# A change to a kernel

A Trainium2 kernel in raw Bass. Each change is traced through the code before it is run; then its result is given, and at the end why.

## The inputs

From the reference program:

~~~python
D_MODEL = 1024
BATCH = 1
SEQ = 512
DEPTH = 1
A_HEADS = 8
A_KV_HEADS = 2
A_HEAD_DIM = 64
WINDOW = 128
BLOCK = 128
N_BUCKETS = 32
MAX_DISTANCE = 128
B_HEADS = 4
B_KEY_DIM = 64
B_VAL_DIM = 128
B_RANK = 16
GATE_TAU = 16.0
CHUNK = 64
N_GROUPS = 4
EXPERTS_PER_GROUP = 8
TOP_K = 2
D_EXPERT = 256
EPS = 1e-6
NEG_INF = -1e30
IN_SPLITS = (
    A_HEADS * A_HEAD_DIM,
    A_KV_HEADS * A_HEAD_DIM,
    A_KV_HEADS * A_HEAD_DIM,
    B_HEADS * B_KEY_DIM,
    B_HEADS * B_KEY_DIM,
    B_HEADS * B_VAL_DIM,
    B_HEADS * B_VAL_DIM,
    B_RANK,
    D_MODEL,
    D_MODEL,
)
IN_WIDTH = sum(IN_SPLITS)
kernel_name = "hybrid_swa_gla_hier_moe_encoder"
_drawn_inputs = setup_inputs
def setup_inputs(seed: int = 0) -> dict:
    key = jax.random.key(seed)
    ks = jax.random.split(key, 22)
    f32 = jnp.float32
    def nrm(k, shape, scale):
        return jax.random.normal(k, shape, f32) * scale
    bk = B_HEADS * B_KEY_DIM
    return {
        "x": nrm(ks[0], (BATCH, SEQ, D_MODEL), 1.0),
        "w_in": nrm(ks[1], (DEPTH, D_MODEL, IN_WIDTH), D_MODEL ** -0.5),
        "rel_bias": nrm(ks[2], (N_BUCKETS, A_HEADS), 0.5),
        "attn_sink": nrm(ks[3], (DEPTH, A_HEADS), 0.5),
        "gla_wr_fwd": nrm(ks[4], (DEPTH, B_RANK, bk), B_RANK ** -0.5),
        "gla_br_fwd": nrm(ks[5], (DEPTH, bk), 0.1),
        "gla_wr_bwd": nrm(ks[6], (DEPTH, B_RANK, bk), B_RANK ** -0.5),
        "gla_br_bwd": nrm(ks[7], (DEPTH, bk), 0.1),
        "gla_norm": 1.0 + nrm(ks[8], (DEPTH, B_VAL_DIM), 0.01),
        "w_branch_a": nrm(ks[9], (DEPTH, A_HEADS * A_HEAD_DIM, D_MODEL), (A_HEADS * A_HEAD_DIM) ** -0.5),
        "w_branch_b": nrm(ks[10], (DEPTH, B_HEADS * B_VAL_DIM, D_MODEL), (B_HEADS * B_VAL_DIM) ** -0.5),
        "w_out": nrm(ks[11], (DEPTH, D_MODEL, D_MODEL), D_MODEL ** -0.5),
        "norm_mix": 1.0 + nrm(ks[12], (DEPTH, D_MODEL), 0.01),
        "norm_ffn": 1.0 + nrm(ks[13], (DEPTH, D_MODEL), 0.01),
        "router_group_w": nrm(ks[14], (DEPTH, D_MODEL, N_GROUPS), D_MODEL ** -0.5),
        "router_group_b": nrm(ks[15], (DEPTH, N_GROUPS), 0.01),
        "router_expert_w": nrm(ks[16], (DEPTH, D_MODEL, N_GROUPS * EXPERTS_PER_GROUP), D_MODEL ** -0.5),
        "router_expert_b": nrm(ks[17], (DEPTH, N_GROUPS * EXPERTS_PER_GROUP), 0.01),
        "expert_w_gate": nrm(ks[18], (DEPTH, N_GROUPS, EXPERTS_PER_GROUP, D_MODEL, D_EXPERT), D_MODEL ** -0.5),
        "expert_w_up": nrm(ks[19], (DEPTH, N_GROUPS, EXPERTS_PER_GROUP, D_MODEL, D_EXPERT), D_MODEL ** -0.5),
        "expert_w_down": nrm(ks[20], (DEPTH, N_GROUPS, EXPERTS_PER_GROUP, D_EXPERT, D_MODEL), D_EXPERT ** -0.5),
        "norm_final": 1.0 + nrm(ks[21], (D_MODEL,), 0.01),
    }
def setup_inputs(seed=0):
    import zlib
    import numpy as np
    out = dict(_drawn_inputs(seed))
    spreads = {}
    factors = {'attn_sink': 28.272,
     'gla_br_bwd': 2.861,
     'gla_norm': 17.917,
     'router_group_b': 44.267,
     'router_expert_b': 14.642,
     'norm_final': 30.056,
     'rel_bias': 2.855,
     'norm_ffn': 4.923}
    for name, (base, spread) in spreads.items():
        noise = np.random.default_rng([zlib.crc32(name.encode()), seed]).standard_normal(out[name].shape)
        drawn = base * np.exp(spread * noise) if base else spread * noise
        out[name] = __import__('jax').numpy.asarray(drawn.astype(out[name].dtype))
    for name, factor in factors.items():
        out[name] = (out[name] * factor).astype(out[name].dtype)
    return out
~~~

## The kernel

This version passes the check below. Parts that the changes do not touch are left out, as marked.

~~~python
import math
from contextlib import ExitStack
import numpy as np
import concourse.bass as bass
from concourse import mybir
F32 = mybir.dt.float32
F32R = mybir.dt.float32r
BF16 = mybir.dt.bfloat16
I32 = mybir.dt.int32
U32 = mybir.dt.uint32
ALU = mybir.AluOpType
ACT = mybir.ActivationFunctionType
AX = mybir.AxisListType.X
P = 128
SEQ = 512
D = 1024
NT = SEQ // P
KC = D // P
HEADS, DH = 8, 64
GRP = 4
BKT = 32
MAXD = 128
BAND = 3 * P
GH, GK, GV, RANK = 4, 64, 128, 16
CHUNK = 64
NCH = SEQ // CHUNK
# ... lines 27 to 37 left out
R_AT = BG_AT + GH * GV
NGRP = 4
# ... lines 40 to 46 left out
CONST = {}
# ... lines 48 to 90 left out
def hybrid_encoder(nc, x, w_in, rel_bias, attn_sink, wr_f, br_f, wr_b, br_b, gla_norm, w_a, w_b, w_out,
# ... lines 92 to 95 left out
    v_dram = nc.dram_tensor("bias_by_distance", (HEADS, 512), F32).ap()
    ctx = ExitStack()
    with ctx:
# ... lines 99 to 103 left out
        K = {n: cst[:, a:b] for n, (a, b) in CONST.items()}
        rw = sb("rw", [P, KC, NG + EXPERTS])
        rb = sb("rb", [P, NG + EXPERTS])
        sink = sb("sink", [P, HEADS])
        gn = sb("gn", [P, GV])
# ... lines 109 to 113 left out
        dec = sb("dec", [P, GH, NCH])
# ... lines 115 to 117 left out
        rs = sb("rs", [P, 8, NT])
# ... lines 119 to 129 left out
        def place_at(at, name, width, dt=F32):
            with ExitStack() as gap:
                if at:
                    gap.enter_context(nc.sbuf_tensor(f"below_{name}", [P, at], F32))
                return gap.enter_context(nc.sbuf_tensor(name, [P, width], dt))
# ... lines 135 to 137 left out
        YA = XL + KC * 512
        TOK = YA + 2 * GRP * 512
        REST = TOK + NT * TOKW
        def v3(t, n):
            return t[:, :].rearrange("p (c n) -> p c n", n=n)
        xh, xl = (v3(place_at(a_, n_, KC * 512, F32R), 512) for a_, n_ in ((XH, "x_high"), (XL, "x_low")))
# ... lines 144 to 150 stand in the diff
        at_ += GRP * 512
        kT = place_at(at_, "kT", 512)
        at_ += 512
        bias = v3(place_at(at_, "bias", HEADS * BAND), BAND)
        at_ += HEADS * BAND
        startup = place_at(at_, "startup", 2048)
        s_sb = v3(place_at(at_, "s_sb", 2 * BAND), BAND)
        at_ += 2 * BAND
# ... lines 159 to 164 stand in the diff
        at_ += 4 * JOBW
        RAW1 = at_
        raw1 = place_at(at_, "w1", 4 * JOBW // 2)
        END1 = at_ + 4 * JOBW // 2
        onehot, maskrow = startup[0:BKT, 0:512], startup[0:HEADS, 512:1024]
        relb, vrow = startup[0:BKT, 1700:1700 + HEADS], startup[0:HEADS, 1024:1536]
        g8 = startup[0:KC, 1536:1536 + P]
        at_ = REST
        qdT = v3(place_at(at_, "qdT", GH * 512), 512)
        at_ += GH * 512
        la = v3(place_at(at_, "la", NT * 512), 512)
# ... lines 176 to 180 left out
        kend = v3(place_at(at_, "kend", NT * 512), 512)
        kend_f = kend.rearrange("p t n -> p (t n)")
        at_ += NT * 512
        S_all = v3(place_at(at_, "S_all", NT * 512), 512)
        S_f = S_all.rearrange("p t n -> p (t n)")
        at_ += NT * 512
        kiT = v3(place_at(at_, "kiT", 2 * 512), 512)
        at_ += 2 * 512
        st = v3(place_at(at_, "states", NCH * 512), 512)
        at_ += NCH * 512
# ... lines 191 to 193 left out
        mg = v3(place_at(at_, "merged", KC * 512), 512)
        at_ += KC * 512
        YB = at_
        ybh, ybl = (v3(place_at(at_ + i_ * 2048, n_, 2048, F32R), 512) for i_, n_ in enumerate(("yb_high", "yb_low")))
        at_ += 4096
        RING2 = at_
        wh2, wl2 = (v3(place_at(at_ + i_ * 2048, n_, 2048, F32R), 1024) for i_, n_ in enumerate(("w2_high", "w2_low")))
        at_ += 4096
        raw2 = v3(place_at(at_, "w2", 2048), 1024)
        at_ += 2048
        at_ = max(at_, END1)
        wr = place_at(at_, "wr", 512)[0:RANK + 1, :]
        sigB = [sigB0, place_at(at_, "sig1", 512)]
        rT = e12_f[:, 3 * 512:4 * 512]
        lnbuf = kend
        mgh, mgl = (v3(place_at(a_, n_, KC * 512, F32R), 512) for a_, n_ in ((XH, "merged_high"), (XL, "merged_low")))
        hn_st = v3(place_at(MG, "hn_st", NT * D), D)
        gffn = place_at(YA + 2 * WSLOT, "gffn", D)[:, :]
        x2 = v3(place_at(YB, "x2", NT * D), D)
        hnT = v3(place_at(0, "hnT", KC * 512), 512)
# ... lines 214 to 233 left out
        bank = [ctx.enter_context(nc.psum_tensor(f"bank{i}", [P, 512], F32)) for i in range(8)]
# ... lines 235 to 268 left out
        units = []
        for side in range(2):
            for jj in range(KC // 2):
                units += [("gate", side, 2 * jj), ("gate", side, 2 * jj + 1), ("branch", side, jj)]
        NF = len(units)
        units += [("out", 0, c) for c in range(KC)]
        landed, total = [], [0, 0]
        for u, what in enumerate(units):
# ... lines 277 to 282 left out
        def unit_used(eng, u):
            kind, side, j = units[u]
            if kind == "gate":
                eng.wait_ge(s["gate_done"], KC * side + j + 1)
            elif kind == "branch":
# ... lines 288 to 300 left out
        items = [(b, kv * GRP + g) for b in range(NT) for kv in range(2) for g in range(GRP)]
        NI = len(items)
        TOK_STEPS = {(5 * k) // 2 + 1: k for k in range(3 * NT)}
        SPLITS = {2: 10, 4: 11, 13: 12, 15: 13}
        LOOP = NI + 8
        FB, TB, SCB = (5, 6), (4, 0), (7, 1)
# ... lines 307 to 315 stand in the diff
            def small_loads():
                wr_v = wr[0:RANK, :].rearrange("r (h d k) -> r d h k", h=GH, d=2)
                br_v = wr[RANK:RANK + 1, :].rearrange("r (h d k) -> r d h k", h=GH, d=2)
# ... lines 319 to 330 left out
            for t in range(NT):
                sp.dma_start(x_in[:, t, :], x[t * P:(t + 1) * P, :]).then_inc(s[f"x_in{t}"], 16)
                if t == 0:
                    sp.dma_start(K["ident"], c_mat[:, 0:P]).then_inc(s["ident_in"], 16)
            sp.dma_start(cst[:, P:], c_mat[:, P:]).then_inc(s["const_in"], 16)
            for k in range(2 * len(jobs)):
                if k == 4:
                    small_loads()
                what, cs = jobs[k // 2], slice(4 * (k % 2), 4 * (k % 2) + 4)
# ... lines 340 to 350 left out
            def load_unit(u):
                kind, side, j = units[u]
                if u >= 2:
                    sp.wait_ge(s["lo2_done"], u - 1)
# ... lines 355 to 358 left out
                elif kind == "out":
                    sp.dma_start(dst, w_out[j * P:(j + 1) * P, :]).then_inc(to, 16)
                elif side == 0:
                    d4 = dst.rearrange("p (c n) -> p c n", c=4)
                    for kv in range(2):
                        rows = w_a[kv * GRP * DH:(kv + 1) * GRP * DH, 256 * j:256 * (j + 1)]
# ... lines 365 to 400 left out
            sp.wait_ge(s["wo_done"], 2 * NT)
# ... lines 402 to 434 left out
        def _(pool):
            roots = [0]
            nc.gpsimd.memset(half[:], -0.5).then_inc(s["mean_done"], 1)
            def inverse_root(dst, sums, n):
                nc.gpsimd.tensor_scalar(dst, sums, 1.0 / n, EPS, ALU.mult, ALU.add).then_inc(s["mean_done"], 1)
# ... lines 440 to 444 left out
                inverse_root(rstd[:, t:t + 1], ss[:, t:t + 1], D).then_inc(s["rstd_done"], 1)
            pool.wait_ge(s["vrow_done"], 1)
            pool.dma_start(v_dram, vrow).then_inc(s["v_out"], 16)
# ... lines 448 to 453 stand in the diff
                    v = kend[:, b, :].rearrange("p (h d k) -> p h d k", h=GH, d=2)[:, :, d, :]
                    kk = tok[:, b, BK_AT:BV_AT].rearrange("p (h k) -> p h k", h=GH)
                    ins = nc.gpsimd.tensor_tensor(v, v, kk, ALU.mult)
                ins.then_inc(s["kend_done"], 1)
            for b in range(NT):
                pool.wait_ge(s["o_sq"], b + 1)
                inverse_root(ors[:, b, :], oss[:, b, :], GV).then_inc(s["o_rs"], 1)
# ... lines 461 to 521 left out
        def _(pe):
            mm = nc.tensor.matmul
            def tr(out_, in_):
                n = in_.shape[0]
                return nc.tensor.transpose(out_, in_, K["ident"][0:n, 0:n])
            THREE = ((0, 0), (0, 1), (1, 0))
            def product(out_, stat, mov, first, last):
                for q_, (a_, b_) in enumerate(THREE):
                    ins_ = mm(out_, stat[a_], mov[b_], start=first and q_ == 0, stop=last and q_ == 2)
                return ins_
# ... lines 532 to 542 left out
            for J in range(2):
# ... lines 544 to 556 left out
                if J == 0:
                    pe.wait_ge(s["const_in"], 16)
                    pe.wait_ge(s["onehot_in"], 48)
                    mm(bank[5][0:HEADS, :], relb, onehot, start=True, stop=True).then_inc(s["v_done"], 1)
            pe.wait_ge(s["lo_done"], 6)
            for c in range(KC):
# ... lines 563 to 579 stand in the diff
                    if t == 0 and c % 4 == 0:
                        pe.wait_ge(s["lo_done"], 2 * J + c // 4 + 1)
                    ts = slice(t * P, (t + 1) * P)
                    ins = product(bank[5 + n % 2][:, 0:GW], (xh[:, c, ts], xl[:, c, ts]),
                                  [job_view(w, J)[:, c, :] for w in (wh1, wl1)], c == 0, c == KC - 1)
# ... lines 585 to 590 stand in the diff
                kv = h // GRP
                if i < 2:
                    pe.wait_ge(s["qk_out"], 5)
                else:
                    pe.wait_ge(s["mx_done"], i - 1)
                mm(bank[i % 2][:, 0:P * len(kb)], qT[kv * DH:(kv + 1) * DH, h % GRP, b * P:(b + 1) * P],
# ... lines 597 to 605 left out
            def values(b):
                kb = key_blocks(b)
                pe.wait_ge(s["ptT_out"], 2 * GRP * (b + 1))
# ... lines 609 to 612 left out
                for k, j in enumerate(kb):
                    for kv in range(2):
                        ins = mm(bank[4][kv * DH:(kv + 1) * DH, :], tok[:, j, V_AT + kv * DH:V_AT + (kv + 1) * DH],
                                 pT[:, kv, k, :], start=(k == 0), stop=(k == len(kb) - 1), skip_group_check=True)
                ins.then_inc(s["pv_done"], 1)
            def gate_or_branch(u):
                kind, side, j = units[u]
                pe.wait_ge(s["lo2_done"], u + 1)
                if u == 0:
                    pe.wait_ge(s["tok_out"], NGRP * NT)
                if kind == "gate":
                    m = KC * side + j
                    if m >= 2:
                        pe.wait_ge(s["mul_done"], m - 1)
                    for c in range(KC):
                        ws = [w[:, u % 2, c * P:(c + 1) * P] for w in (wh2, wl2)]
                        ins_ = product(bank[FB[j % 2]][:, :], ws, (xh[:, c, :], xl[:, c, :]), c == 0, c == KC - 1)
                    ins_.then_inc(s["gate_done"], 1)
                else:
# ... lines 632 to 634 left out
                    for o in range(2):
                        pe.wait_ge(s["sig_done"], KC * side + 2 * j + o + 1)
                        for c in range(4):
                            ws = [w[:, u % 2, c * 256 + o * P:c * 256 + (o + 1) * P] for w in (wh2, wl2)]
                            ins_ = product(bank[FB[o]][:, :], ws, [y_[:, c, :] for y_ in ys], c == 0, c == 3)
                        ins_.then_inc(s["br_done"], 1)
            for i in range(LOOP):
                if i < NI:
# ... lines 643 to 651 left out
            pe.wait_ge(s["mx_done"], NI)
            pe.wait_ge(s["ptT_out"], NI)
            pe.wait_ge(s["ya_out"], NT)
            pe.wait_ge(s["small_in"], 160)
            def turn_r():
                for b in range(NT):
                    ins_ = tr(bank[4][0:RANK, b * P:(b + 1) * P], tok[:, b, R_AT:R_AT + RANK])
                ins_.then_inc(s["rt_done"], 1)
            def low_rank(b):
# ... lines 661 to 664 left out
                mm(bank[2 + b % 2][:, :], rT[0:RANK + 1, b * P:(b + 1) * P], wr, start=True, stop=True).then_inc(s["z_done"], 1)
            def whole_decay():
                pe.wait_ge(s["la_done"], NT + 1)
                for b in range(NT):
                    for h in range(GH):
                        at = (h * NT + b) * 2
                        ins_ = mm(bank[TB[1]][:, at:at + 2], la[:, b, h * P:(h + 1) * P], K["ind"], start=True, stop=True)
                ins_.then_inc(s["dk_done"], 1)
            def heads(ap, d):
                return ap.rearrange("p (h d k) -> p h d k", h=GH, d=2)[:, :, d, :]
            def cum(b):
# ... lines 676 to 694 left out
            def scores(b):
# ... lines 696 to 704 left out
            def updates(b):
# ... lines 706 to 708 left out
                else:
                    pe.wait_ge(s["u_out"], 2 * b)
                for c in range(2):
                    rows = slice(c * CHUNK, (c + 1) * CHUNK)
                    for h in range(GH):
                        ins = mm(bank[2 + c][:, h * GV:(h + 1) * GV], kend[rows, b, h * P:(h + 1) * P],
                                 tok[rows, b, BV_AT + h * GV:BV_AT + (h + 1) * GV], start=True, stop=True)
                    ins.then_inc(s["u_done"], 1)
            def outputs(b):
                pe.wait_ge(s["sc_out"], 2 * (b + 1))
                if b == 0:
                    pe.wait_ge(s["st_done"], 1)
# ... lines 721 to 725 left out
                for h in range(GH):
                    cols = slice(h * GV, (h + 1) * GV)
                    mm(o[:, cols], S_all[:, b, h * P:(h + 1) * P], tok[:, b, BV_AT + h * GV:BV_AT + (h + 1) * GV],
                       start=True, stop=False, skip_group_check=True)
                    for c in range(2):
                        ins = mm(o[c * CHUNK:(c + 1) * CHUNK, cols],
                                 qdT[:, h, b * P + c * CHUNK:b * P + (c + 1) * CHUNK],
                                 st[:, 2 * b + c, cols], start=False, stop=(c == 1), skip_group_check=True)
# ... lines 734 to 743 left out
            for name, i in PLAN:
                if name == "rt":
                    turn_r()
                elif name == "F":
                    gate_or_branch(i)
                elif name == "z":
                    low_rank(i)
                elif name == "dk":
                    whole_decay()
                elif name == "cum":
                    cum(i)
                elif name == "turn":
                    turn_qk(i)
                elif name == "scores":
                    scores(i)
                elif name == "upd":
                    updates(i)
                elif name == "out":
# ... lines 762 to 768 stand in the diff
                               [w[:, (NF + c) % 2, ns] for w in (wh2, wl2)], c == 0, c == KC - 1)
# ... lines 770 to 781 stand in the diff
                pe.wait_ge(s["hn_done"], t + 1)
                for c in range(KC):
                    ins = tr(bank[2 * t + c // 4][:, (c % 4) * P:(c % 4 + 1) * P], hn_st[:, t, c * P:(c + 1) * P])
                    if c % 4 == 3:
                        ins.then_inc(s["hT_done"], 1)
            def route(t):
                pe.wait_ge(s["hnT_outA"], t + 1)
                pe.wait_ge(s["hnT_outD"], t + 1)
                for c in range(KC):
                    ins = mm(bank[2 * t][:, 0:NG + EXPERTS], hnT[:, c, t * P:(t + 1) * P], rw[:, c, :],
# ... lines 792 to 800 left out
            for t in range(NT):
                for u in range(t + 1):
                    ins = mm(bank[7][:, t * EXPERTS:(t + 1) * EXPERTS], (beforeb if u == t else onesb)[:, :], selb[:, u, :],
                             start=(u == 0), stop=(u == t))
            ins.then_inc(s["rank_done"], 1)
            for u in range(NT):
                ins = mm(bank[5][0:1, 0:EXPERTS], onesb[:, 0:1], selb[:, u, :], start=(u == 0), stop=(u == NT - 1),
                         skip_group_check=True)
            ins.then_inc(s["cnt_done"], 1)
            for k in range(2 * NT):
                pe.wait_ge(s["hot_done"], k + 1)
                ins = mm(bank[4][:, 0:P], hot[:, k, 0, :], hot[:, k, 1, :], start=(k == 0), stop=(k == 2 * NT - 1))
# ... lines 813 to 820 left out
            def gate_up(n, slot, loads):
# ... lines 822 to 824 left out
                for m in range(2):
                    pe.wait_ge(m_in[slot][m], 32 * loads)
                    for c in range(KC):
                        for e in range(2):
                            ins = mm(bank[2][e * SLOTS:(e + 1) * SLOTS, m * FE:(m + 1) * FE], xgT[:, c, e * SLOTS:(e + 1) * SLOTS],
# ... lines 830 to 879 left out
        def _(act):
            A = nc.scalar.activation
# ... lines 882 to 896 left out
            def split_high(k):
# ... lines 898 to 901 left out
                if J >= 5:
                    act.wait_ge(s["tokp_done"], NT * (J - 4))
                for raw, h, _ in half_pieces(k):
                    ins_ = A(h, raw, ACT.Copy)
                ins_.then_inc(s["hi_done"], 1)
# ... lines 907 to 915 left out
            for g in range(GRP):
# ... lines 917 to 920 left out
                A(qT[:, g, :], bank[g][:, :], ACT.Copy, scale=DH ** -0.5).then_inc(s["qk_out"], 1)
            act.wait_ge(s["w_used"], 3)
            A(kT[:], bank[4][:, :], ACT.Copy).then_inc(s["qk_out"], 1)
            split_high(8)
            split_high(9)
            def tok_evac(n):
                g, t = TOK_ORDER[n // NT], n % NT
                act.wait_ge(s["tokp_done"], n + 1)
# ... lines 929 to 933 left out
            def exps(i):
# ... lines 935 to 942 left out
                A(esk[:, i % 2:i % 2 + 1], sink[:, h:h + 1], ACT.Exp, bias=nmx[:, i % 2:i % 2 + 1])
                A(p_sb[:, i % 2, 0:n], s_sb[:, i % 2, 0:n], ACT.Exp, bias=nmx[:, i % 2:i % 2 + 1],
                  accum_out=den[:, i % 2:i % 2 + 1]).then_inc(s["exp_done"], 1)
            def pT_evac(i):
                nk = len(key_blocks(items[i][0]))
                act.wait_ge(s["pt_done"], i + 1)
                if i >= 2 * GRP and i % (2 * GRP) == 0:
                    act.wait_ge(s["pv_done"], i // (2 * GRP))
                A(pT[:, i // GRP % 2, 0:nk, (i % GRP) * P:(i % GRP + 1) * P],
                  bank[2 + i % 2][:, 0:nk * P].rearrange("p (k n) -> p k n", k=nk), ACT.Copy).then_inc(s["ptT_out"], 1)
            def ya_evac(b):
                act.wait_ge(s["pv_done"], b + 1)
                A(yah[:, :, b * P:(b + 1) * P], bank[4][:, :].rearrange("p (g n) -> p g n", g=GRP), ACT.Copy
                  ).then_inc(s["ya_hi"], 1)
            def split_high2(u):
                act.wait_ge(raw2_in[u % 2], landed[u])
                if u >= 2:
                    unit_used(act, u - 2)
                A(wh2[:, u % 2, :], raw2[:, u % 2, :], ACT.Copy).then_inc(s["hi2_done"], 1)
            def gate_sigmoid(side, j):
                m = KC * side + j
                act.wait_ge(s["gate_done"], m + 1)
                if side == 1 and j >= 2:
                    act.wait_ge(s["merged"], j - 1)
                A(sigB[j % 2][:, :] if side else mg[:, j, :], bank[FB[j % 2]][:, :], ACT.Sigmoid).then_inc(s["sig_done"], 1)
            for i in range(LOOP):
                if i in SPLITS:
                    split_high(SPLITS[i])
                if i == 27:
                    act.wait_ge(s["lo_done"], 2 * len(jobs))
# ... lines 973 to 981 stand in the diff
                    pT_evac(i - 2)
                if i in TOK_STEPS:
                    tok_evac(NT + TOK_STEPS[i])
                if i >= 7 and (i - 7) % (2 * GRP) == GRP and (i - 7) // (2 * GRP) < NT:
# ... lines 986 to 992 stand in the diff
                A(lnbuf[:, b, :], bank[2 + b % 2][:, :], ACT.Abs).then_inc(s["abs_done"], 1)
                if b == NT - 1:
                    act.wait_ge(s["abs_done"], NT)
                    n_ = step(A(lnbuf, lnbuf, ACT.Exp, scale=-1.0))
                    act.wait_ge(s["act_step"], n_)
                    A(lnbuf, lnbuf, ACT.Ln, bias=1.0).then_inc(s["ln_done"], 1)
            def decays():
                act.wait_ge(s["dk_done"], 1)
                A(dec[:].rearrange("p h n -> p (h n)"), bank[TB[1]][:, 0:GH * NCH], ACT.Exp).then_inc(s["dec_done"], 1)
# ... lines 1002 to 1008 left out
            def qk_evac(b):
                act.wait_ge(s["gt_done"], 2 * b + 1)
                A(qdT[:, :, b * P:(b + 1) * P], bank[TB[0]][:, :].rearrange("p (h n) -> p h n", h=GH), ACT.Copy,
                  scale=GK ** -0.5).then_inc(s["gt_out"], 1)
# ... lines 1013 to 1016 left out
            def u_evac(b):
                for c in range(2):
                    n = 2 * b + c
                    act.wait_ge(s["u_done"], n + 1)
                    if n < NCH - 1:
                        ins = A(st[0:GK, n + 1, :], bank[2 + c][0:GK, :], ACT.Copy)
                    if n > 0:
                        ins = A(st[GK:P, n - 1, :], bank[2 + c][GK:P, :], ACT.Copy)
                    ins.then_inc(s["u_out"], 1)
            def silu_gate():
                act.wait_ge(s["tok_out"], NGRP * NT)
                g_all = tok[:, :, BG_AT:BG_AT + GH * GV]
                A(g_all, g_all, ACT.Silu).then_inc(s["silu_done"], 1)
            def squares(b):
                act.wait_ge(s["o_done"], b + 1)
                for h in range(GH):
                    ins_ = A(la[:, b, h * GV:(h + 1) * GV], bank[TB[b % 2]][:, h * GV:(h + 1) * GV], ACT.Square,
                             accum_out=oss[:, b, h:h + 1])
                ins_.then_inc(s["o_sq"], 1)
# ... lines 1036 to 1087 left out
            A(rs[:, 6, :], rs[:, 6, :], ACT.Exp).then_inc(s["rexp_done"], 1)
# ... lines 1089 to 1134 left out
        def _(dve):
# ... lines 1136 to 1141 left out
            def link(ins):
                dve.wait_ge(s["dve_step"], step(ins))
            def bc(ap, n):
                return ap.unsqueeze(len(ap.shape)).to_broadcast(list(ap.shape) + [n])
            def squares(t):
                dve.wait_ge(s[f"x_in{t}"], 16)
                V.tensor_tensor_reduce(junk_d[:, :], x_in[:, t, :], x_in[:, t, :], 1.0, 0.0, ALU.mult, ALU.add,
                                       ss[:, t:t + 1]).then_inc(s["ssD_done"], 1)
                dve.wait_ge(s["ssD_done"], t // 2 + 1)
            def scaled(t):
                dve.wait_ge(s["rstd_done"], t + 1)
                V.tensor_scalar(x_in[:, t, :], x_in[:, t, :], rstd[:, t:t + 1], None, ALU.mult).then_inc(s["xn_done"], 1)
# ... lines 1154 to 1159 left out
            def split_low(k):
                dve.wait_ge(s["hi_done"], k + 1)
                for raw, h, l in half_pieces(k):
                    ins_ = V.tensor_tensor(l, raw, h.bitcast(F32), ALU.subtract)
                ins_.then_inc(s["lo_done"], 1)
            for k in range(2):
                split_low(k)
            dve.wait_ge(s["gcol_done"], 1)
            for c in range(KC):
                dve.wait_ge(s["xh_done"], c + 1)
                V.scalar_tensor_tensor(out=xl[:, c, :], in0=bank[c][:, :], scalar=gcol[:, c:c + 1],
                                       in1=xh[:, c, :].bitcast(F32), op0=ALU.mult, op1=ALU.subtract).then_inc(s["xl_done"], 1)
            for k in range(2, 4):
                split_low(k)
            dve.wait_ge(s["v_done"], 1)
# ... lines 1175 to 1186 stand in the diff
            V.tensor_copy(beforeb[:], K["before"]).then_inc(s["cb_done"], 1)
            V.tensor_copy(onesb[:], K["ones"]).then_inc(s["cb_done"], 1)
            def maxima(i):
                b, h = items[i]
# ... lines 1191 to 1193 left out
                if i == 0:
                    dve.wait_ge(s["small_in"], 160)
                    dve.wait_ge(s["bias_done"], HEADS)
                if i >= 2:
                    dve.wait_ge(s["exp_done"], i - 1)
                V.tensor_tensor_reduce(s_sb[:, i % 2, 0:n], bank[i % 2][:, 0:n], bias[:, h, at:at + n], 1.0,
                                       sink[:, h:h + 1], ALU.add, ALU.max, mx[:, i % 2:i % 2 + 1]).then_inc(s["mx_done"], 1)
                dve.wait_ge(s["mx_done"], i + 1)
                V.tensor_scalar(nmx[:, i % 2:i % 2 + 1], mx[:, i % 2:i % 2 + 1], -1.0, None, ALU.mult).then_inc(s["nmx_done"], 1)
            def normalise(i):
                n = P * len(key_blocks(items[i][0]))
                j = i % 2
                dve.wait_ge(s["exp_done"], i + 1)
                link(V.tensor_tensor(den[:, j:j + 1], den[:, j:j + 1], esk[:, j:j + 1], ALU.add))
                link(V.reciprocal(den[:, j:j + 1], den[:, j:j + 1]))
                V.tensor_scalar(p_sb[:, j, 0:n], p_sb[:, j, 0:n], den[:, j:j + 1], None, ALU.mult).then_inc(s["norm_done"], 1)
            def ya_low(b):
                dve.wait_ge(s["ya_hi"], b + 1)
                V.tensor_tensor(yal[:, :, b * P:(b + 1) * P], bank[4][:, :].rearrange("p (g n) -> p g n", g=GRP),
                                yah[:, :, b * P:(b + 1) * P].bitcast(F32), ALU.subtract).then_inc(s["ya_out"], 1)
            def split_low2(u):
                dve.wait_ge(s["hi2_done"], u + 1)
                V.tensor_tensor(wl2[:, u % 2, :], raw2[:, u % 2, :], wh2[:, u % 2, :].bitcast(F32), ALU.subtract
                                ).then_inc(s["lo2_done"], 1)
            for i in range(LOOP):
                if i < NI:
# ... lines 1220 to 1240 stand in the diff
            def log_decay():
                dve.wait_ge(s["ln_done"], 1)
                dve.wait_ge(s["la_done"], NT)
                V.tensor_tensor(la_f, la_f, kend_f, ALU.subtract).then_inc(s["la_done"], 1)
            def decayed(b):
                for w, at in ((0, BQ_AT), (1, BK_AT)):
                    dve.wait_ge(s["ecum_done"], 3 * b + w + 1)
                    o = e12[:, b % 2, w, :].rearrange("p (h d k) -> p h d k", h=GH, d=2)
                    src = tok[:, b, at:at + GH * GK].rearrange("p (h k) -> p h k", h=GH)
                    for d in range(2):
# ... lines 1251 to 1256 stand in the diff
                    if d == 1:
# ... lines 1258 to 1281 stand in the diff
                    g_all = tok[:, b, BG_AT:BG_AT + GH * GV].rearrange("p (h n) -> p h n", h=GH)
                    ins_ = V.tensor_tensor(g_all, g_all, gn[:].unsqueeze(1).to_broadcast([P, GH, GV]), ALU.mult)
                link(ins_)
            def normed_gla(b):
# ... lines 1286 to 1288 left out
                for h in range(GH):
                    cols = slice(h * GV, (h + 1) * GV)
                    ins_ = V.scalar_tensor_tensor(out=e12[:, b % 2, 0, cols], in0=bank[TB[b % 2]][:, cols],
                                                  scalar=ors[:, b, h:h + 1], in1=tok[:, b, BG_AT + h * GV:BG_AT + (h + 1) * GV],
                                                  op0=ALU.mult, op1=ALU.mult)
                ins_.then_inc(s["yt_in"], 1)
# ... lines 1295 to 1298 left out
            def merge(side, jj):
                for j in (2 * jj, 2 * jj + 1):
# ... lines 1301 to 1304 left out
                    V.tensor_tensor(gated, gated, bank[FB[j % 2]][:, :], ALU.mult).then_inc(s["mul_done"], 1)
                if side == 1:
                    for j in (2 * jj, 2 * jj + 1):
                        dve.wait_ge(s["mul_done"], KC + j + 1)
                        V.tensor_tensor(mg[:, j, :], mg[:, j, :], sigB[j % 2][:, :], ALU.add).then_inc(s["merged"], 1)
# ... lines 1310 to 1312 left out
            for name, i in PLAN:
                if name == "z":
                    below_zero(i)
                    if i == NT - 1:
                        log_decay()
                elif name == "cum":
# ... lines 1319 to 1326 stand in the diff
                    yb_low(i)
                elif name == "F":
                    if units[i][0] == "branch":
                        merge(*units[i][1:])
                    split_low2(i + 2)
                    if i == 7:
                        gate_weights()
                    if i == NF - 2:
# ... lines 1335 to 1338 left out
            for u in range(NF + 2, len(units)):
                split_low2(u)
            V.memset(rs[:, 7, :], 0.0).then_inc(s["gs_done"], 1)
            def residual(t):
                if t == 0:
                    dve.wait_ge(s["res_in"], 16 * NT)
                for n in range(2):
                    k = 2 * t + n
                    dve.wait_ge(s["wo_done"], k + 1)
                    cols = slice(n * 512, (n + 1) * 512)
                    V.tensor_tensor(x2[:, t, cols], x2[:, t, cols], bank[k][:, :], ALU.add).then_inc(s["x2_done"], 1)
            def normed(t):
# ... lines 1351 to 1353 left out
                V.scalar_tensor_tensor(out=hn_st[:, t, :], in0=x2[:, t, :], scalar=rstd2[:, t:t + 1], in1=gffn,
                                       op0=ALU.mult, op1=ALU.mult).then_inc(s["hn_done"], 1)
# ... lines 1356 to 1359 left out
            def router_out(t):
                dve.wait_ge(s["rl_done"], t + 1)
                V.tensor_tensor(lg[:, t, :], bank[2 * t][:, 0:NG + EXPERTS], rb[:], ALU.add).then_inc(s["rl_out"], 1)
# ... lines 1363 to 1373 left out
            gmax, gsum, v1, v2, key, w1, ex = (rs[:, k, :] for k in (0, 1, 2, 3, 4, 5, 6))
# ... lines 1375 to 1392 left out
            for k, oh in enumerate((hot1, hot2)):
                ins = V.tensor_tensor(sel[:, k].rearrange("p t (g i) -> p t g i", g=NG), bc(g_hot, NE),
                                      oh.unsqueeze(2).to_broadcast([P, NT, NG, NE]), ALU.mult)
            link(ins)
            V.tensor_tensor(selb[:], sel[:, 0], sel[:, 1], ALU.add).then_inc(s["selb_done"], 1)
# ... lines 1398 to 1418 left out
            dve.wait_ge(s["wo_done"], 2 * NT)
            for k in range(2 * NT):
                V.tensor_scalar(hot[:, k, 0, :], K["iota"], pf[:, 0, k:k + 1], None, ALU.is_equal)
                V.tensor_scalar(hot[:, k, 1, :], K["iota"], pf[:, 1, k:k + 1], K["tokval"][:, k:k + 1],
                                ALU.is_equal, ALU.mult).then_inc(s["hot_done"], 1)
# ... lines 1424 to 1442 left out
            def hidden(n):
                dve.wait_ge(s["silu2_done"], n + 1)
                V.tensor_tensor(h_sb, h_silu, bank[2][:, FE:2 * FE], ALU.mult).then_inc(s["h_done"], 1)
# ... lines 1446 to 1482 left out
            def final_add(t):
                dve.wait_ge(s[f"z{t}"], 16)
                for w in range(2):
                    V.scalar_tensor_tensor(out=x2[:, t, :], in0=zt[:, t, w, :], scalar=wts[:, w, t:t + 1], in1=x2[:, t, :],
                                           op0=ALU.mult, op1=ALU.add).then_inc(s["f_add"], 1)
                    if w == 0:
                        dve.wait_ge(s["f_add"], 2 * t + 1)
            def final_norm(t):
                dve.wait_ge(s["f_rs"], t + 1)
                V.scalar_tensor_tensor(out=x2[:, t, :], in0=x2[:, t, :], scalar=rstd3[:, t:t + 1], in1=gfin,
                                       op0=ALU.mult, op1=ALU.mult).then_inc(s["f_done"], 1)
# ... lines 1494 to 1521 left out
~~~

## The check

Each version is built for the chip and then run in the instruction-level simulator with its race detector on. The run must end, and the outputs must be finite and agree with the reference within bounds. A version can fail by a data race, a semaphore race, a deadlock, NaN or inf, wrong values, a read of memory that it has not written, or a refusal by the build. The simulator fills memory that was never written with NaN and refuses most reads of bytes that still belong to an earlier tile. The race detector takes semaphore waits and drains, with what follows from them, as order. Queue order serves between TensorE's matmuls and transposes, except in the row-tile case below; on another engine it does not order a compute instruction's write after an earlier compute instruction's read, whatever the distance. It also counts as data races, when nothing orders them, two engines on one PSUM bank and 32-partition quadrant, reads included; two matmuls from different row tiles of one tiling mode into one bank and quadrant; and two Pool instructions in which different Q7 cores both read or both write the same 16 partitions, the cores being counted from each operand's start partition. A wait on an engine's compute instruction covers its earlier compute instructions. Most reads of SBUF or PSUM bytes last written under another tensor's name are refused, padding included.

## Change 1, to the kernel above

~~~diff
--- before.py
+++ after.py
@@ -144,7 +144,6 @@
         yah, yal = (v3(place_at(YA + i_ * 2048, n_, 2048, F32R), 512) for i_, n_ in enumerate(("ya_high", "ya_low")))
         tok = v3(place_at(TOK, "tok", NT * TOKW), TOKW)
         x_in = v3(place_at(YA, "x_in", NT * D), D)
-        toeplitz = v3(place_at(TOK, "toeplitz", HEADS * BAND), BAND)
         junk, junk_d = (place_at(TOK + HEADS * BAND + i_ * D, f"squares{i_}", D) for i_ in range(2))
         at_ = REST
         qT = v3(place_at(at_, "qT", GRP * 512), 512)
@@ -159,6 +158,7 @@
         p_sb = v3(place_at(at_, "p_sb", 2 * BAND), BAND)
         at_ += 2 * BAND
         pT = place_at(at_, "pT", 6 * 512)[:, :].rearrange("p (v k n) -> p v k n", v=2, k=3)
+        toeplitz = v3(place_at(at_, "toeplitz", HEADS * BAND), BAND)
         at_ += 6 * 512
         JOBW = KC * GW
         wh1, wl1 = place_at(at_, "w1_high", 2 * JOBW, F32R), place_at(at_ + 2 * JOBW, "w1_low", 2 * JOBW, F32R)
@@ -307,9 +307,9 @@
         EARLY = {31: 0, 34: 1}
         PLAN = ([("rt", 0), ("F", 2), ("z", 0), ("z", 1), ("z", 2), ("z", 3), ("F", 3), ("F", 4), ("dk", 0), ("cum", 0),
                  ("turn", 0), ("cum", 1), ("scores", 0), ("F", 5), ("turn", 1), ("cum", 2), ("scores", 1), ("F", 6),
-                 ("turn", 2), ("cum", 3), ("scores", 2), ("F", 7), ("turn", 3), ("scores", 3), ("upd", 0), ("F", 8), ("upd", 1),
-                 ("upd", 2), ("F", 9), ("upd", 3), ("state", 0), ("F", 10), ("state", 1), ("F", 11), ("out", 0), ("out", 1), ("F", 12),
-                 ("ty", 0), ("ty", 1), ("out", 2), ("out", 3), ("F", 13), ("ty", 2), ("ty", 3)]
+                 ("turn", 2), ("cum", 3), ("scores", 2), ("F", 7), ("upd", 0), ("turn", 3), ("scores", 3), ("upd", 1), ("F", 8),
+                 ("upd", 2), ("upd", 3), ("state", 0), ("F", 9), ("state", 1), ("F", 10), ("out", 0), ("out", 1), ("F", 11),
+                 ("ty", 0), ("ty", 1), ("out", 2), ("out", 3), ("F", 12), ("ty", 2), ("ty", 3), ("F", 13)]
                 + [("F", u) for u in range(14, NF)])
         @block.sync
         def _(sp):
@@ -448,6 +448,14 @@
             pool.wait_ge(s["v_out"], 16)
             pool.dma_start(toeplitz, bass.AP(v_dram.tensor, 0, [[1, P], [512, HEADS], [1, BAND]])
                            ).then_inc(s["toep_in"], 16)
+            pool.wait_ge(s["exp_done"], NI)
+            nc.gpsimd.memset(rT[0:32, :], 1.0).then_inc(s["s_zero"], 1)
+            pool.wait_ge(s["pv_done"], NT)
+            pool.wait_ge(s["tokp_done"], NGRP * NT)
+            for k, zeros in enumerate((S_f, st[0:GK, 0, :], st[GK:P, NCH - 1, :])):
+                pool.wait_ge(s["s_zero"], k + 1)
+                nc.gpsimd.memset(zeros, 0.0).then_inc(s["s_zero"], 1)
+            pool.wait_ge(s["s_zero"], 4)
             for b in range(NT):
                 pool.wait_ge(s["ecum_done"], 3 * (b + 1))
                 for d in range(2):
@@ -563,17 +571,18 @@
                 ws = [job_view(w, 2)[:, c, :] for w in (wh1, wl1)]
                 ins = product(bank[4][:, :], ws, (xh[:, c, :], xl[:, c, :]), c == 0, c == KC - 1)
             ins.then_inc(s["w_used"], 1)
-            pe.wait_ge(s["toep_in"], 16)
-            for h in range(HEADS):
-                if h == 0:
-                    pe.wait_ge(s["vrow_done"], 1)
-                if h >= 3:
-                    pe.wait_ge(s["bias_done"], h - 2)
-                mm(bank[5 + h % 3][:, 0:BAND], K["flip"], toeplitz[:, h, :], start=True, stop=True).then_inc(s["flip_done"], 1)
+            def flips():
+                pe.wait_ge(s["toep_in"], 16)
+                pe.wait_ge(s["qk_out"], GRP)
+                for h in range(HEADS):
+                    if h >= 3:
+                        pe.wait_ge(s["bias_done"], h - 2)
+                    mm(bank[(7, 2, 3)[h % 3]][:, 0:BAND], K["flip"], toeplitz[:, h, :], start=True, stop=True
+                       ).then_inc(s["flip_done"], 1)
             def tok_step(n):
                 t, J = n % NT, 3 + n // NT
                 if n == 0:
-                    pe.wait_ge(s["bias_done"], HEADS)
+                    pe.wait_ge(s["vrow_done"], 1)
                 if n >= 2:
                     pe.wait_ge(s["tok_out"], n - 1)
                 for c in range(KC):
@@ -585,6 +594,9 @@
                 ins.then_inc(s["tokp_done"], 1)
             for n in range(NT):
                 tok_step(n)
+                if n == 1:
+                    flips()
+            pe.wait_ge(s["bias_done"], HEADS)
             def logits(i):
                 b, h = items[i]
                 kb = key_blocks(b)
@@ -762,7 +774,6 @@
                     outputs(i)
                 elif name == "ty":
                     turn_y(i)
-            pe.wait_ge(s["mul_done"], 2 * KC)
             def project(k, c):
                 ts, ns = slice((k // 2) * P, (k // 2 + 1) * P), slice((k % 2) * 512, (k % 2 + 1) * 512)
                 return product(bank[k][:, :], (mgh[:, c, ts], mgl[:, c, ts]),
@@ -770,12 +781,19 @@
             for c in range(KC - 2):
                 pe.wait_ge(s["ml_done"], c + 1)
                 pe.wait_ge(s["lo2_done"], NF + c + 1)
-                for k in range(2 * NT):
+                for k in (0, 1, 2, 3, 4, 7, 5, 6):
+                    if c == 0 and k == 5:
+                        pe.wait_ge(s["mul_done"], 2 * KC)
                     ins = project(k, c)
                 ins.then_inc(s["out_used"], 1)
             pe.wait_ge(s["ml_done"], KC)
+            pe.wait_ge(s["lo2_done"], NF + KC - 1)
+            for k in range(NT):
+                project(k, KC - 2)
             pe.wait_ge(s["lo2_done"], NF + KC)
-            for k in range(2 * NT):
+            for k in range(NT):
+                project(k, KC - 1).then_inc(s["wo_done"], 1)
+            for k in range(NT, 2 * NT):
                 project(k, KC - 2)
                 project(k, KC - 1).then_inc(s["wo_done"], 1)
             def turn_hn(t):
@@ -973,9 +991,9 @@
                     split_high2(0)
                 if i == 30:
                     split_high2(1)
-                if i - 1 in EARLY:
-                    gate_sigmoid(*units[EARLY[i - 1]][1:])
-                    split_high2(EARLY[i - 1] + 2)
+                if i - 3 in EARLY:
+                    gate_sigmoid(*units[EARLY[i - 3]][1:])
+                    split_high2(EARLY[i - 3] + 2)
                 if i < NI:
                     exps(i)
                 if 2 <= i < NI + 2:
@@ -986,7 +1004,7 @@
                     ya_evac((i - 7) // (2 * GRP))
             def rT_evac():
                 act.wait_ge(s["rt_done"], 1)
-                act.wait_ge(s["s_zero"], 2)
+                act.wait_ge(s["s_zero"], 1)
                 A(rT[0:RANK, :], bank[4][0:RANK, :], ACT.Copy).then_inc(s["rT_out"], 1)
             def absolute(b):
                 act.wait_ge(s["la_done"], b + 1)
@@ -1175,12 +1193,11 @@
             V.tensor_tensor(vrow, bank[5][0:HEADS, :], maskrow, ALU.add).then_inc(s["vrow_done"], 1)
             for k in range(4, 6):
                 split_low(k)
+            split_low(6)
+            split_low(7)
             for h in range(HEADS):
                 dve.wait_ge(s["flip_done"], h + 1)
-                V.tensor_copy(bias[:, h, :], bank[5 + h % 3][:, 0:BAND]).then_inc(s["bias_done"], 1)
-                if h == 3:
-                    split_low(6)
-                    split_low(7)
+                V.tensor_copy(bias[:, h, :], bank[(7, 2, 3)[h % 3]][:, 0:BAND]).then_inc(s["bias_done"], 1)
             split_low(8)
             split_low(9)
             dve.wait_ge(s["const_in"], 16)
@@ -1220,21 +1237,14 @@
                     maxima(i)
                 if i in (27, 30):
                     split_low2((i - 27) // 3)
-                if i - 1 in EARLY:
-                    split_low2(EARLY[i - 1] + 2)
+                if i - 4 in EARLY:
+                    split_low2(EARLY[i - 4] + 2)
                 if 1 <= i < NI + 1:
                     normalise(i - 1)
                 if i in SPLITS:
                     split_low(SPLITS[i])
                 if i >= 12 and (i - 12) % (2 * GRP) == 0 and (i - 12) // (2 * GRP) < NT:
                     ya_low((i - 12) // (2 * GRP))
-            dve.wait_ge(s["exp_done"], NI)
-            dve.wait_ge(s["pv_done"], NT)
-            dve.wait_ge(s["tokp_done"], NGRP * NT)
-            link(V.memset(S_f, 0.0))
-            V.memset(rT[0:32, :], 1.0).then_inc(s["s_zero"], 2)
-            link(V.memset(st[0:GK, 0, :], 0.0))
-            link(V.memset(st[GK:P, NCH - 1, :], 0.0))
             def below_zero(b):
                 dve.wait_ge(s["z_done"], b + 1)
                 V.tensor_scalar(la[:, b, :], bank[2 + b % 2][:, :], 0.0, None, ALU.min).then_inc(s["la_done"], 1)
@@ -1251,6 +1261,8 @@
                         ins = V.tensor_tensor(o[:, :, d, :], o[:, :, d, :], src, ALU.mult)
                     ins.then_inc(s["kd_done"], 1)
             def masked(b):
+                if b == 0:
+                    dve.wait_ge(s["s_zero"], 2)
                 for d, m in ((0, "triF"), (1, "exF")):
                     dve.wait_ge(s["sc_done"], 2 * b + d + 1)
                     mask = K[m].bitcast(U32).unsqueeze(1).to_broadcast([P, GH, P])
@@ -1258,24 +1270,24 @@
                         dve.wait_ge(s["sc_out"], 2 * b + 1)
                     V.copy_predicated(S_all[:, b, :].rearrange("p (h n) -> p h n", h=GH), mask,
                                       bank[SCB[d]][:, :].rearrange("p (h n) -> p h n", h=GH)).then_inc(s["sc_out"], 1)
-            def states(part):
-                if part == 0:
+            def state_forward(k):
+                dve.wait_ge(s["u_out"], k + 1)
+                if k == 1:
                     dve.wait_ge(s["dec_done"], 1)
-                    dve.wait_ge(s["u_out"], 2 * NT)
-                for k in range(1, NCH // 2) if part == 0 else range(NCH // 2, NCH - 1):
-                    for h in range(GH):
-                        cols = slice(h * GV, (h + 1) * GV)
-                        n = k
-                        V.scalar_tensor_tensor(out=st[0:GK, n + 1, cols], in0=st[0:GK, n, cols], scalar=dec[0:GK, h, n:n + 1],
-                                               in1=st[0:GK, n + 1, cols], op0=ALU.mult, op1=ALU.add)
-                        n = NCH - 1 - k
-                        ins_ = V.scalar_tensor_tensor(out=st[GK:P, n - 1, cols], in0=st[GK:P, n, cols],
-                                                      scalar=dec[GK:P, h, n:n + 1], in1=st[GK:P, n - 1, cols],
-                                                      op0=ALU.mult, op1=ALU.add)
-                    if k < NCH - 2:
-                        link(ins_)
-                if part == 1:
-                    ins_.then_inc(s["st_done"], 1)
+                for h in range(GH):
+                    cols = slice(h * GV, (h + 1) * GV)
+                    ins_ = V.scalar_tensor_tensor(out=st[0:GK, k + 1, cols], in0=st[0:GK, k, cols], scalar=dec[0:GK, h, k:k + 1],
+                                                  in1=st[0:GK, k + 1, cols], op0=ALU.mult, op1=ALU.add)
+                link(ins_)
+            def state_backward(n):
+                for h in range(GH):
+                    cols = slice(h * GV, (h + 1) * GV)
+                    ins_ = V.scalar_tensor_tensor(out=st[GK:P, n - 1, cols], in0=st[GK:P, n, cols],
+                                                  scalar=dec[GK:P, h, n:n + 1], in1=st[GK:P, n - 1, cols],
+                                                  op0=ALU.mult, op1=ALU.add)
+                link(ins_)
+                if n == 1:
+                    V.memset(rs[:, 6, :], 0.0).then_inc(s["st_done"], 1)
             def gate_weights():
                 dve.wait_ge(s["silu_done"], 1)
                 for b in range(NT):
@@ -1319,8 +1331,12 @@
                     decayed(i)
                 elif name == "scores":
                     masked(i)
+                elif name == "upd":
+                    for k in {0: (1,), 1: (2, 3), 2: (4, 5), 3: (6,)}[i]:
+                        state_forward(k)
                 elif name == "state":
-                    states(i)
+                    for n in range(NCH - 2, NCH // 2 - 1, -1) if i == 0 else range(NCH // 2 - 1, 0, -1):
+                        state_backward(n)
                 elif name == "out":
                     normed_gla(i)
                 elif name == "ty":
~~~

### Trace

1. Diff hunks in order.
 - `toeplitz` moves from TOK to the bytes of `pT` (8*384 = 3072 columns, equal to 6*512).
 - PLAN: `upd 0` goes ahead of `turn 3`, the F units shift, and `upd 2`, `upd 3`, `state 0` become adjacent.
 - Pool gains the memsets of rT, S_f and two st slices, on `s_zero` 1 to 4.
 - PE: `flips()` runs after tok_step 1, in banks 7, 2, 3.
 - PE tail: the `mul_done` wait and the order of `project` change.
 - ACT: EARLY offset 1 becomes 3; the rT wait becomes `s_zero` 1.
 - DVE: split_low 6 and 7 precede the bias copies; the EARLY offset becomes 4; memsets and three waits are removed.
 - DVE: `masked` waits `s_zero` 2; `states` becomes `state_forward` and `state_backward`; the dispatch changes.

2. Bytes of `toeplitz`. With offsets from REST: qT 0, kT 2048, bias 2560, startup and s_sb 5632, p_sb 6400, pT 7168. Startup runs to 7680, so `g8` (7168..7296) and `relb` (7332..7340) lie under toeplitz. Does the DMA overwrite them before they are read? Pool waits `vrow_done`, whose DVE producer follows the waits `gcol_done` and `v_done`; `v_done` is the matmul that reads relb. The line reading g8 is left out, but `gcol_done` comes after its use. Vrow at 6656..7168 does not overlap toeplitz. Closed.

3. Later use of those bytes. PE reads toeplitz in the flips and then waits `bias_done` >= 8 before any logits. `pT_evac` waits `pt_done`, which follows on PE. The first pT write is therefore ordered.

4. Banks of the flips. Banks 2 and 3 held q products; `qk_out` >= 4 covers all four ACT copies. Bank 7 held the x transpose; DVE's xl read of it precedes the lo_done 6 that PE waited for, and DVE had waited `xh_done` 8, which covers ACT. tok_step 0 and 1 use banks 5 and 6; bank 5's reader is vrow, covered by `vrow_done`. For h=3, bank 7 is reused after `bias_done` 1, and for h=7 bank 2 after 5. Correct.

5. Could the startup cycle? tok_step 0 needs lo_done 7 and 8. DVE now issues split_low 6 and 7 before waiting `flip_done`, so they do not depend on the flips. The flips need toep_in from Pool and qk_out 4 from ACT; neither needs bias_done on the printed lines. No cycle.

6. Pool memsets. The five omitted lines 176..180 hide e12's exact place. With la at 2048..4096 and e12 next, rT is 5632..6144, inside s_sb, whose last reader is the ACT exp; `exp_done` 32 covers it. S_all at 8192..10240 is in pT: `pv_done` 4. st at 11264..15360 is in wh1: `tokp_done` 16. Do different cores touch one partition group? `st[GK:P, ...]` starts at partition 64, but each memset waits the previous `s_zero`, and a final wait for 4 precedes the kend multiplies. Values 1, 2, 3, 4 are met in turn, and all operands are SBUF.

7. Readers of the zeros. `masked(0)` waits `s_zero` 2, so S_f is zeroed before copy_predicated. Slots `st[0:64,0]` and `st[64:128,7]` are read by PE in `outputs`; Pool's kend_done follows its wait for 4, but PE's wait on kend is in lines 706 to 708, left out. u_evac never writes those two slots. rT_evac waits 1, the rT memset alone.

8. Waits removed from DVE: exp_done 32, pv_done 4, tokp_done 16. DVE's next write, la over bias, waits `z_done`. PE reaches that only after `mx_done` 32, `ptT_out` 32, `ya_out` 4 and all its tok steps and values. The WAR on bias closes through mx_done.

9. EARLY. ACT does unit 0 at i=34 and unit 1 at i=37; LOOP is 40. DVE does split_low2(2) at 35 and (3) at 38. Unit 2 on PE waits lo2_done 3 after its loop. Every trip exists, and hi2_done is issued before it is needed.

10. PLAN and banks 2 and 3. `upd 0` now precedes turn 3 and scores 3. The turn banks are (4,0) on the evacuation printed, and the score banks are (7,1), so neither touches 2 or 3. The wait against cum's evacuation at b=0 is left out; nothing is concluded from it.

11. Forward states. u_evac increments u_out once per n: n=0 writes st[0:64,1] (u_out 1), n=1 writes st[0:64,2] and st[64:,0] (2), n=6 writes st[0:64,7] and st[64:,5] (7), n=7 writes only `st[GK:P, n - 1, :]`, st[64:,6] (8). state_forward(1) waits 2, reads slot 1 and updates slot 2: covered. k=3 waits 4 for slot 4: covered. k=6 waits 7 for slot 7: covered. `dec_done` is waited at k=1. Each step is linked.

12. Backward states. The `state 0` range is n = 6, 5, 4. The first trip, state_backward(6), reads in0 = st[64:128,6] and updates st[64:128,5]. Slot 6 is written by u_evac n=7, whose completion is u_out 8. Which DVE wait covers it? `state_backward` contains no `u_out` wait. The preceding `upd 3` runs only k=6, with `dve.wait_ge(s["u_out"], k + 1)`, that is 7. PLAN has `("upd", 3), ("state", 0)` adjacent, so no F or other branch intervenes. `link` waits only `dve_step`, DVE's own counter. The removed line was `dve.wait_ge(s["u_out"], 2 * NT)`, that is 8.

13. Could another chain order it? ACT's n=7 copy waits `u_done` 8 and follows the increment to 7 in ACT's queue; reaching 7 says nothing about a later instruction. DVE's earlier waits (sc_done, ecum_done, hi2_done) concern events ahead of u_evac(3). The later trips n=5 and 4 read slots behind n=6. The ACT write and DVE read of st[64:128,6] are unordered in SBUF.

14. Tail. Banks 0 to 4 and 7 start before `mul_done` 16; banks 5 and 6, the FB banks, wait for it. Each bank keeps c = 0..7 in order with its own start and stop, and lo2_done NF+7 and NF+8 precede their slices. Bank 0 and 4 readers precede yb, which the side-1 branches consume. `st_done` on the rs memset covers the earlier DVE work.

15. Weighing. Step 12 is missing synchronisation on any schedule, and between ACT and DVE the race detector takes only waits and drains, with what follows from them, as order. Stale or leftover wh1 bytes could also be read there, but the unordered pair itself is the first fault. No certain deadlock or build refusal was found ahead of it. The forecast is a data race between u_evac(3)'s n=7 copy and state_backward(6).

Verdict before the run: it fails with a data race (chance of passing: 5 in 100).

### Result

The version failed with a data race.

~~~text
RaceCondition: Single-core race (core 0)
READ(states) without proper synchronization with prior op WRITE(states) which is Activation instruction #214, but this READ is only synchronized with Activation instructions through #213.
Prior Instruction I-3648 : ACT Activation wait:S[u_done]>=8 out=[dt.float32@states_set+265216:[[4096, 64], [1, 512]]] in=[dt.float32@bank3_set+32768:[[512, 64], [1, 512]], 0, 1, 0] func=ActivationFunctionType.Copy  update:S[u_out]++1
Current Instruction I-4553 : DVE TensorScalarPtr wait:S[dve_step]>=71 out=[dt.float32@states_set+264704:[[4096, 64], [1, 128]]] in=[dt.float32@states_set+265216:[[4096, 64], [1, 128]], dt.float32@dec_set+2054:[[32, 64], [1, 1]], dt.float32@states_set+264704:[[4096, 64], [1, 128]]] op0=AluOpType.mult reverse0=False op1=AluOpType.add reverse1=False apply_transpose=False is_tensor_scalar_addr=False is_scalar_tensor_tensor=True is_tensor_tensor_scan=False negate_second_output=False 
~~~

## Trying a fix

Step 12 found this: the prior write is Activation #214, waiting `u_done` 8, while DVE is ordered only through #213, `u_out` 7. The wait `dve_step` 71 is `link`. The first backward trip, n = 6, needs `u_out` 8, so the wait belongs there; the forward waits count right.

~~~diff
--- before.py
+++ after.py
@@ -1281,4 +1281,6 @@
                 link(ins_)
             def state_backward(n):
+                if n == NCH - 2:
+                    dve.wait_ge(s["u_out"], 2 * NT)
                 for h in range(GH):
                     cols = slice(h * GV, (h + 1) * GV)
~~~

ACT raises `u_out` once in each of eight copies, so 2 * NT is reached, after PE's `upd 3`, which needs nothing from the backward pass. The wait precedes the first read of slot 6, and queue order carries it to later trips; `st_done` then also covers ACT's reads of banks 2 and 3. The left-out `outputs` and evacuation lines, and the reordered tail, could hide a second race. That risk is moderate. Chance of passing: 85 in 100.

The patched version passed the check.

The run confirms that the wait for `u_out` 8 closes the race and that the reordered tail and the left-out lines hide no second fault from the check; the patched version was not run on a chip. It cures the fault and keeps every part of the change. The forecast's "once in each of eight copies" is false: `u_evac` makes 14 copies and raises `u_out` once per n, eight times.

## Why change 1 failed

The deciding rule, from the message and the code, is that a wait for 7 covers nothing issued after the seventh increment. The passing kernel was protected by `dve.wait_ge(s["u_out"], 2 * NT)` at the head of part 0 of `states`. The Trainium skill's architecture page says that engines run in parallel and synchronise only through semaphores, and calls unsynchronised access to the same memory a real hazard. A chip could therefore read slot 6 before the copy lands (not run).

The trace in hindsight. Step 12 decided it, and step 13 rightly ruled out the other chains. The recounted `u_out` values, slots, offsets, bank reuse and loop trips agree with the code. Step 8 has one false statement, without effect on the verdict: `la` over bias is not DVE's next write after the loop. `("F", 2)` stands ahead of `("z", 0)` in PLAN, and unit 2 is a branch, so `merge` and `split_low2(4)` write first. The step's point that the write of `la` waits `z_done` still holds.

Step 2 rested partly on the unprinted reader of g8, step 6 on the unprinted place of e12, step 7 left the PE wait on kend open, and step 10 left the cum evacuation open. The patched version passed with those lines unchanged and with no added wait on `s_zero`, which settles all four for the checker.

To carry over. When one loop guarded by a single full-count wait is split into parts with per-step waits, compute for each step the highest producer increment that its reads and writes need, and make sure that its own wait or an earlier one in the same queue reaches it. A part that runs in the reverse direction may need the last increment at once.
